# A change to a kernel

A Trainium2 kernel in raw Bass. Each change is traced through the code before it is run; then its result is given, and at the end why.

## The inputs

From the reference program:

~~~python
D_MODEL = 1024
BATCH = 1
SEQ = 512
DEPTH = 2
N_MIXERS = 4
D_FF = 2816
NORM_EPS = 1e-6
N_SUBLAYERS = 3
N_ADA = 3 * N_SUBLAYERS
POOL_WINDOWS = (2, 4, 8, 16)
POOL_GROUP = D_MODEL // len(POOL_WINDOWS)
POOL_MAX_W = max(POOL_WINDOWS)
FOX_HEADS = 16
FOX_HEAD_DIM = D_MODEL // FOX_HEADS
FOX_BLOCK = 128
S5_GROUP = 16
S5_GROUPS = D_MODEL // S5_GROUP
S5_STATE = 64
S5_DT_MIN = 1e-3
S5_DT_MAX = 1e-1
CONV_WIDTH = 3
LAYERS_PER_MIXER = tuple(len(range(m, DEPTH, N_MIXERS)) for m in range(N_MIXERS))
N_BRANCH = 4
BRANCH_WIDTH = 256
MLA_HEADS = 4
MLA_Q_LORA = 384
MLA_KV_LORA = 128
MLA_NOPE = 64
MLA_ROPE = 32
MLA_V = 64
FNET_GROUPS = 4
FNET_GROUP_DIM = 64
DIFF_HEADS = 4
DIFF_HEAD_DIM = 32
HGRN_HEADS = 4
HGRN_KEY_DIM = 64
HGRN_VAL_DIM = 64
HGRN_CHUNK = 64
D_FF_2 = -(-8 * D_MODEL // (3 * 256)) * 256
ROPE_THETA = 10000.0
Q_BLOCK = 128
EPS = 1e-6
IN_TOTAL = sum(IN_WIDTHS)
_drawn_inputs = setup_inputs
def setup_inputs(seed=0):
    out = dict(first_inputs(seed))
    for name, value in second_inputs(seed + 1).items():
        if name != "x":
            out[name + "_2"] = value
    return out
def setup_inputs(seed=0):
    import zlib
    import numpy as np
    out = dict(_drawn_inputs(seed))
    spreads = {}
    factors = {'norm_g': 3.896,
     'pool_scale': 3.194,
     'fox_q_gain': 8.0,
     'fox_k_gain': 8.0,
     'ln_mix_2': 3.004,
     'mla_g_qa_2': 8.0,
     'mla_g_kva_2': 8.0,
     'mla_g_qn_2': 8.0,
     'mla_g_kn_2': 8.0,
     'diff_g_qn_2': 8.0,
     'diff_g_kn_2': 8.0,
     'diff_g_sub_2': 33.15,
     'hgrn_g_on_2': 30.564,
     'ln_ffn_2': 4.047,
     'diff_lk2_2': 3.165}
    for name, (base, spread) in spreads.items():
        noise = np.random.default_rng([zlib.crc32(name.encode()), seed]).standard_normal(out[name].shape)
        drawn = base * np.exp(spread * noise) if base else spread * noise
        out[name] = jnp.asarray(drawn.astype(out[name].dtype))
    for name, factor in factors.items():
        out[name] = (out[name] * factor).astype(out[name].dtype)
    return out
~~~

## The kernel

This version passes the check below. Parts that the changes do not touch are left out, as marked.

~~~python
from contextlib import ExitStack
import numpy as np
import concourse.bass as bass
from concourse import mybir
F32 = mybir.dt.float32
F32R = mybir.dt.float32r
BF16 = mybir.dt.bfloat16
U8 = mybir.dt.uint8
ALU = mybir.AluOpType
ACT = mybir.ActivationFunctionType
AX = mybir.AxisListType
P = 128
S = 512
D = 1024
DC = D // P
FF = 2816
FC = FF // P
TB = S // P
LAYERS = 2
EPS = 1e-6
STAGES = 4
WORDS = 8 * P
DOWN_K = [(0, 8), (8, 8), (16, 6)]
# ... lines 24 to 29 left out
    col, at = {}, 0
# ... lines 31 to 34 left out
        col[name] = at
# ... lines 36 to 43 left out
        self.unit = 0
        self.pair = 0
        self.xchunk = 0
# ... lines 47 to 50 left out
        self.item = 0
        self.block = 0
        self.head = 0
        self.opair = 0
        self.qk = 0
        self.turn = 0
        self.split_o = 0
        self.part = 0
# ... lines 59 to 62 left out
def build(nc, A, out):
    ctx = ExitStack()
    with ctx:
        def sem(name):
            return ctx.enter_context(nc.semaphore(name))
# ... lines 68 to 78 left out
        CH = S * 4
# ... lines 80 to 89 left out
        h_hi = at("h_hi", [P, DC * S], F32R, "h")
        h_lo = at("h_lo", [P, DC * S], F32R, "h", DC * CH)
# ... lines 92 to 103 left out
        sq = at("sq", [P, 2 * S], F32, "pairs", 4 * CH)
# ... lines 105 to 114 left out
        ident, ones, blk64, blk32, rot32, rot96, mask = (
            consts[:, CONST[c]:CONST[c] + P] for c in ("ident", "ones", "blk64", "blk32", "rot32", "rot96", "mask"))
        dft = consts[:, CONST["dft"]:CONST["dft"] + 2 * P]
        negident_r = small("negident_r", 16, F32R)
        ident_bf = small("ident_bf", P, BF16)
        mask_bf = small("mask_bf", P, BF16)
# ... lines 121 to 125 left out
        nmax = small("nmax", 16)
        rsum = small("rsum", 16)
        rinv = small("rinv", 16)
# ... lines 129 to 133 left out
        eps = small("eps", 1)
        bank = [ctx.enter_context(nc.psum_tensor(f"bank{i}", [P, S], F32)) for i in range(8)]
        GATE, UP, Y, STAT, MODS = bank[0:2], bank[2:4], bank[4:6], bank[6], bank[7]
# ... lines 137 to 142 left out
        unit_done = sem("unit_done")
# ... lines 144 to 147 left out
        x_written = sem("x_written")
# ... lines 149 to 168 left out
        z_ready = sem("z_ready")
# ... lines 170 to 175 left out
        gln_ready = sem("gln_ready")
        grstd_ready = sem("grstd_ready")
        gnormed = sem("gnormed")
        score_ready = sem("score_ready")
        nmax_ready = sem("nmax_ready")
        exp_ready = sem("exp_ready")
        p_scaled = sem("p_scaled")
        turned = sem("turned")
        pt_ready = [sem("pt_ready_even"), sem("pt_ready_odd")]
        head_done = sem("head_done")
        qk_hi_ready = sem("qk_hi_ready")
# ... lines 187 to 192 stand in the diff
        cum_ready = sem("cum_ready")
        part_done = sem("part_done")
# ... lines 195 to 220 left out
        def chunk(t, i, n=1):
            if isinstance(i, int):
                return t[:, i * S:(i + n) * S]
            return t[:, bass.ds(i * S, n * S)]
# ... lines 225 to 236 left out
        def rbuf(i, rows):
            return chunk((sg, prod)[i % 4 // 2], i % 2)[0:rows]
        def wk(i, m=1):
            return work[:, i * S:(i + m) * S]
        def rk(i):
# ... lines 242 to 255 stand in the diff
            return rk((FOX_QH if kind == "q" else FOX_KH) + c % 2)
        def fox_low(kind, c):
            return rk(FOX_AT[kind] + c % 2)
        fox_cum_parts = rk(FOX_CUM + 1)
        fox_cum_high = [(wk(FOX_CUM)[0:16], fox_cum_parts[r:r + 16]) for r in (0, 64)]
        fox_cum_low = [(wk(FOX_CUM)[0:16], fox_cum_parts[0:16], fox_cum_parts[r + 32:r + 48]) for r in (0, 64)]
        o_hi = at("o_hi", [P, 8 * S], F32R, "work", 28 * CH)
        o_lo = at("o_lo", [P, 8 * S], F32R, "work", 36 * CH)
# ... lines 264 to 269 left out
        def ex(i, m=1):
            return extra[:, i * S:(i + m) * S]
# ... lines 272 to 303 left out
        def diff_attention():
            def rows(m):
# ... lines 306 to 318 left out
        LEVELS = [256, 128, 64, 32, 16, 8, 4, 2, 1, 0]
# ... lines 320 to 323 left out
        def h_scores(hp, c):
            return ex(c) if hp == 0 else (ex(4), ex(5), wk(26), wk(27))[c]
        def fox_head(h):
            r = slice((h % 2) * 64, (h % 2) * 64 + 64)
            c = h // 2
# ... lines 329 to 336 stand in the diff
                return A["ffn_w_in"][l, s], A["ffn_w_out"][l, s]
            return A["w_gate_up_2"][i - 4], A["w_down_2"][i - 4]
# ... lines 339 to 346 left out
        def _(sp):
# ... lines 348 to 357 left out
            def ada_load(m, v, back=0):
# ... lines 359 to 365 left out
                rows = A["ada_w"][n.vec // 9, k * P:(k + 1) * P]
# ... lines 367 to 483 left out
                def link(ins):
                    chain[0] += 1
                    ins.then_inc(win_ready, 1)
                    pool.wait_ge(win_ready, chain[0])
# ... lines 488 to 506 left out
        def _(act):
            n = Tally()
            def convert(rel, i=0, per=STAGES):
# ... lines 510 to 513 left out
                act.wait_ge(w_loaded[slot], 16 * (u // STAGES + 1) + 16 * (per // STAGES) * i)
                if not (isinstance(i, int) and i == 0 and u < 2):
                    act.wait_ge(unit_done, per * i + u - 1)
                nc.scalar.activation(w_hi[:, w * WORDS:(w + 1) * WORDS], stage[:, slot * WORDS:(slot + 1) * WORDS],
                                     ACT.Copy).then_inc(w_hi_ready, 1)
            def squares(d, i=0, per=0):
# ... lines 520 to 525 stand in the diff
                nc.scalar.activation(chunk(sq, d % 2), chunk(x, d + per * i), ACT.Square).then_inc(sq_ready, 1)
            def norm():
                act.wait_ge(stat_ready, n.norm + 1)
                nc.scalar.activation(rstd[:], STAT[:], ACT.Ln, scale=1.0 / D, bias=eps[:, 0:1]).then_inc(ln_ready, 1)
                act.wait_ge(ln_ready, n.norm + 1)
                nc.scalar.activation(rstd[:], rstd[:], ACT.Exp, scale=-0.5).then_inc(rstd_ready, 1)
                n.norm += 1
            def normed(shift):
                for k in range(DC):
                    e = (n.norm - 1) * DC + k
                    act.wait_ge(t_ready, e + 1)
                    nc.scalar.activation(chunk(h_hi, k), chunk(sg, k % 2), ACT.Identity,
                                         bias=shift[:, k:k + 1]).then_inc(h_hi_ready, 1)
            def ffn(i):
# ... lines 540 to 556 left out
                def step_out(j):
                    for c in range(12):
                        last = j == 1 and c == 11
# ... lines 560 to 648 left out
            def output_product(count=DC):
                for d in range(count - 1):
                    convert(d + 2)
                    squares(d)
                squares(count - 1)
                convert(count + 1)
                n.unit += count
                n.xchunk += DC
            def pool_mixer():
                act.dma_start(wk(POOL_R, 4).rearrange("p (g t) -> p g t", g=4), A["window_rc"].partition_broadcast(P)) \
                    .then_inc(rc_loaded, 16)
                for k in range(DC):
                    e = (n.norm - 1) * DC + k
                    act.wait_ge(t_ready, e + 1)
                    nc.scalar.activation(wk(POOL_H + k), chunk(sg, k % 2), ACT.Identity,
                                         bias=shift_of(1)[:, k:k + 1]).then_inc(h_hi_ready, 1)
# ... lines 665 to 675 left out
                n.unit += 4
                n.xchunk += DC
# ... lines 678 to 734 stand in the diff
                nc.scalar.activation(prod[0:16, 0:S], prod[0:16, 0:S], ACT.Exp).then_inc(gate_steps, 1)
                act.wait_ge(gate_steps, 2)
                nc.scalar.activation(prod[0:16, 0:S], prod[0:16, 0:S], ACT.Ln, bias=ones[0:16, 0:1]) \
# ... lines 738 to 770 stand in the diff
                n.square += 2 * DC
                n.block += TB * 2 * DC
                n.turn += TB * 2 * DC
                n.head += 2 * DC
                n.opair += DC
                output_product()
            def parts(dsts):
                for dst in dsts:
                    rows, cols = dst.shape
                    act.wait_ge(part_done, n.part + 1)
                    nc.scalar.activation(dst, bank[n.z % 4][0:rows, 0:cols], ACT.Copy).then_inc(z_ready, 1)
                    n.part += 1
                    n.z += 1
            def splits(srcs, oc):
                for c, src in enumerate(srcs):
                    nc.scalar.activation(chunk(o_hi, oc + c), src, ACT.Copy).then_inc(split_hi, 1)
# ... lines 787 to 832 left out
            def mix(l):
# ... lines 834 to 855 left out
                small_norms(diff_sub_norms)
                act.wait_ge(gnormed, n.item)
# ... lines 858 to 863 stand in the diff
                recurrence(0)
                recurrence(1)
# ... lines 866 to 868 left out
                def step(j):
                    for nn in range(2):
                        for c, (kind, d) in enumerate(MERGE_UNITS):
                            rel = nn * 10 + c
# ... lines 873 to 922 left out
        def _(dve):
            n = Tally()
            chain = [0]
            def link(ins):
                chain[0] += 1
                ins.then_inc(dve_chain, 1)
                dve.wait_ge(dve_chain, chain[0])
# ... lines 930 to 997 left out
            def residual(d, y, i=0, per=0):
                cd = coef[:, d + per * i:d + per * i + 1]
                nc.vector.scalar_tensor_tensor(chunk(x, d + per * i), y, cd, chunk(x, d + per * i),
                                               ALU.mult, ALU.add).then_inc(x_written, 1)
            def ffn(i, s):
# ... lines 1003 to 1035 left out
                for j in range(2):
                    for c in range(12):
                        last = j == 1 and c == 11
                        if not last:
                            convert(c + 2, j, 12)
                        if c % 3 == 2:
                            dve.wait_ge(unit_done, n.unit + 12 * j + c + 1)
                            residual(c // 3, Y[(c // 3) % 2][:], j, 4)
                        if last:
                            convert(c + 2, j, 12)
                n.unit += 3 * DC
            def converts(count):
# ... lines 1048 to 1060 stand in the diff
                q = n.square
                rows = it["rows"]
                if q >= 2:
                    dve.wait_ge(gsum_done, q - 1)
                nc.vector.tensor_tensor(chunk(sq, q % 2)[0:rows], it["srcs"][a][0:rows], it["srcs"][a][0:rows],
                                        ALU.mult).then_inc(gsq_ready, 1)
# ... lines 1067 to 1083 left out
                            ins = nc.vector.scalar_tensor_tensor(dst[0:it["rows"]], src[0:it["rows"]],
                                                                 gn[0:it["rows"]], r, ALU.mult, ALU.mult)
# ... lines 1086 to 1093 left out
            def attention(at_):
                heads, causal = at_["heads"], at_["causal"]
                mp = len(heads[0]["maps"])
                def width(b):
                    return (b + 1) * P if causal else S
                def maxima(h):
                    for a in range(mp):
                        for b in range(TB):
                            e = n.block + (h * mp + a) * TB + b
                            col = (h % 2) * 8 + a * 4 + b
                            dve.wait_ge(score_ready, e + 1)
                            nc.vector.tensor_reduce(nmax[:, col:col + 1], bank[b][:, 0:width(b)], AX.X, ALU.max,
                                                    negate=True).then_inc(nmax_ready, 1)
# ... lines 1107 to 1196 left out
                    link(nc.vector.tensor_tensor(t, bank[4 + n.rot % 2][0:r["rows"], :], r["sin"], ALU.mult))
# ... lines 1198 to 1376 left out
            def fox(s):
                def low_weights(kind, c):
                    convert(fox_unit[kind, c] + 2)
                def squared(kind, c):
                    q = 2 * c + (kind == "k")
                    dve.wait_ge(z_ready, fox_unit[kind, c] + 1)
                    if q >= 2:
                        dve.wait_ge(gsum_done, q - 1)
                    src = fox_raw(kind, c)
                    nc.vector.tensor_tensor(chunk(sq, q % 2), src, src, ALU.mult).then_inc(gsq_ready, 1)
                def normed(kind, c):
                    item = 2 * c + (kind == "k")
                    dve.wait_ge(grstd_ready, item + 1)
                    gn = sgain[:, 0:1] if kind == "q" else vec[:, VEC["fox_k"]:VEC["fox_k"] + 1]
                    nc.vector.scalar_tensor_tensor(fox_raw(kind, c), fox_raw(kind, c), gn, rbuf(item, P), ALU.mult,
                                                   ALU.mult).then_inc(gnormed, 1)
                def low(src, hi, lo):
                    dve.wait_ge(qk_hi_ready, n.qk + 1)
                    nc.vector.tensor_tensor(lo, src, hi.bitcast(F32), ALU.subtract).then_inc(qk_ready, 1)
# ... lines 1396 to 1429 stand in the diff
                dve.wait_ge(z_ready, 1)
                f, cum = wk(FOX_F)[0:16], wk(FOX_CUM)[0:16]
                link(nc.vector.tensor_scalar(f, f, vec[0:16, VEC["fox_b"]:VEC["fox_b"] + 1], None, ALU.add))
                link(nc.vector.tensor_scalar(prod[0:16, S:2 * S], f, -1.0, None, ALU.mult))
                nc.vector.tensor_tensor(prod[0:16, 0:S], f, prod[0:16, S:2 * S], ALU.min).then_inc(gate_steps, 1)
                low_weights("q", 0)
                squared("q", 0)
                dve.wait_ge(gate_steps, 3)
                link(nc.vector.scalar_tensor_tensor(f, f, 0.0, prod[0:16, 0:S], ALU.min, ALU.subtract))
# ... lines 1439 to 1478 stand in the diff
                n.square += 2 * DC
                n.block += TB * 2 * DC
                n.turn += TB * 2 * DC
# ... lines 1482 to 1488 stand in the diff
            link(nc.vector.tensor_copy(ident_bf[:], ident))
            link(nc.vector.tensor_copy(hmask[:], wk(40, 2)))
            link(nc.vector.memset(negident_r[:].bitcast(F32), 0.0))
            for r in (0, 32, 64, 96):
                link(nc.vector.tensor_scalar(negident_r[r:r + 16, :], ident[r:r + 16, r:r + 16], -1.0, None, ALU.mult))
            nc.vector.tensor_copy(mask_bf[:], mask).then_inc(consts_set, 1)
            logits = vec[:, VEC["lb"]:VEC["lb"] + 8].rearrange("p (a l c) -> p a l c", a=2, l=2)
            big = lbw[:, 0:4].rearrange("p (a c) -> p a c", a=2)
            first = lbw[:, 4:8].rearrange("p (a c) -> p a c", a=2)
# ... lines 1498 to 1539 left out
        def _(pe):
            n = Tally()
            def products(dst, rel, ks, hi, lo, first, last, i=0, per=STAGES, cols=P, col=0, more=False):
                u = n.unit + rel
                w = u % 2
                pe.wait_ge(w_lo_ready, per * i + u + 1)
                for a, k in enumerate(ks):
                    at_ = w * WORDS + a * cols + col
                    wh, wl = w_hi[:, at_:at_ + P], w_lo[:, at_:at_ + P]
                    nc.tensor.matmul(dst, wh, chunk(hi, k), start=first and a == 0, stop=False)
                    nc.tensor.matmul(dst, wh, chunk(lo, k), start=False, stop=False)
                    ins = nc.tensor.matmul(dst, wl, chunk(hi, k), start=False, stop=last and a == len(ks) - 1)
                if not more:
                    ins.then_inc(unit_done, 1)
# ... lines 1554 to 1678 left out
                    def turn(kc):
                        t = n.turn + 4 * h + kc
                        if t >= 2:
                            pe.wait_ge(pt_ready[t % 2], t // 2)
                        for b in range(kc if causal else 0, TB):
                            ins = nc.tensor.transpose(bank[4 + t % 2][:, b * P:(b + 1) * P],
                                                      at_["p"](h, 0)[:, b * S + kc * P:b * S + (kc + 1) * P], ident)
                        ins.then_inc(turned, 1)
                    def weigh(kc):
                        t = n.turn + 4 * h + kc
                        lo = kc * P if causal else 0
                        pe.wait_ge(pt_ready[t % 2], t // 2 + 1)
                        ins = nc.tensor.matmul(ob[rows:rows + 64, lo:S], heads[h]["v"][kc], at_["pt"](kc)[:, lo:S],
                                               start=kc == 0, stop=kc == TB - 1)
                        if kc == TB - 1:
                            ins.then_inc(head_done, 1)
# ... lines 1695 to 1710 left out
            def output_product(hi, lo, ready, count):
                for d in range(DC):
                    if d >= 2:
                        pe.wait_ge(x_written, n.xchunk + d - 1)
                    if d == 0:
                        for k in range(DC):
                            pe.wait_ge(ready, count + k + 1)
                            products(Y[0][:], 0, (k,), hi, lo, k == 0, k == DC - 1, col=k * P, more=k < DC - 1)
                    else:
                        products(Y[d % 2][:], d, range(DC), hi, lo, True, True)
                n.unit += DC
# ... lines 1722 to 1738 left out
                    nc.tensor.matmul(bank[4 + n.rot % 2][0:r["rows"], :], r["rot"], xc, start=True, stop=True) \
# ... lines 1740 to 1780 left out
            def mix(l):
# ... lines 1782 to 1844 left out
                def step(j):
                    for nn in range(2):
                        for c, (kind, d) in enumerate(MERGE_UNITS):
                            rel = nn * 10 + c
# ... lines 1849 to 1853 left out
                            else:
                                if isinstance(j, int) and j == 0 and rel == 1:
                                    pe.wait_ge(split_ready, n.split)
                                    pe.wait_ge(o_ready, n.opair)
                                if not (isinstance(j, int) and j == 0 and n.merge + nn * DC + d == 0):
                                    pe.wait_ge(gated_ready, 16 * j + n.merge + nn * DC + d)
                                for m in range(4):
                                    ks = (4 * j + 2 * nn, 4 * j + 2 * nn + 1)
                                    products(bank[4 + m][:], rel, ks, o_hi, o_lo, True, True, j, 20, cols=4 * P,
                                             col=m * P, more=m < 3)
                looped(pe, 2, step)
                n.unit += 40
# ... lines 1866 to 1964 stand in the diff
                n.square += 2 * DC
                n.block += TB * 2 * DC
                n.turn += TB * 2 * DC
# ... lines 1968 to 1974 stand in the diff
                if d >= 4:
                    pe.wait_ge(x_written, d - 3)
                for t in range(TB):
                    ins = nc.tensor.transpose(bank[d % 4][:, t * P:(t + 1) * P],
                                              xin[:, t * D + d * P:t * D + (d + 1) * P], ident)
# ... lines 1980 to 2015 left out
        for kind in ("ffn0", ("pool", "fox")[l], "ffn1"):
# ... lines 2017 to 2061 left out
    first = (i % 32) < 16
# ... lines 2063 to 2069 left out
    scale = (i[:, None] // 64 == i[None] // 64) / np.sqrt(64.0 * S)
# ... lines 2071 to 2086 left out
def kernel(**inputs):
# ... lines 2088 to 2094 left out
    A = {name: nc.dram_tensor(f"in_{name}", a.shape, mybir.dt.from_np(a.dtype), kind="ExternalInput").ap()
# ... lines 2096 to 2100 left out
~~~

## The check

Each version is built for the chip and then run in the instruction-level simulator with its race detector on. The run must end, and the outputs must be finite and agree with the reference within bounds. A version can fail by a data race, a semaphore race, a deadlock, NaN or inf, wrong values, a read of memory that it has not written, or a refusal by the build. The simulator fills memory that was never written with NaN and refuses most reads of bytes that still belong to an earlier tile.

## Change 1, to the kernel above

~~~diff
--- before.py
+++ after.py
@@ -187,6 +187,9 @@
         qk_ready = sem("qk_ready")
         o_hi_ready = sem("o_hi_ready")
         o_ready = sem("o_ready")
+        fox_turned = sem("fox_turned")
+        fox_pt_act = sem("fox_pt_act")
+        fox_pt_dve = sem("fox_pt_dve")
         gate_steps = sem("gate_steps")
         v_turned = sem("v_turned")
         v_ready = sem("v_ready")
@@ -242,14 +245,35 @@
             return work_r[:, i * S:(i + 1) * S]
         POOL_H, POOL_W, POOL_R, POOL_P = 0, 8, 24, 28
         POOL_Y = bank[4:6] + bank[0:4] + bank[6:8]
-        FOX_Q, FOX_QH, FOX_K, FOX_KH, FOX_V, FOX_P, FOX_T, FOX_F, FOX_CUM = 0, 2, 4, 6, 8, 10, 18, 22, 23
+        FOX_Q, FOX_QH, FOX_K, FOX_KH, FOX_V, FOX_P, FOX_F, FOX_CUM = 0, 2, 4, 6, 8, 10, 18, 19
         fox_order = [("f", 0), ("q", 0), ("k", 0), ("v", 0), ("q", 1)]
         for pair_ in range(DC - 1):
             fox_order += [("k", pair_ + 1), ("v", pair_ + 1)] + ([("q", pair_ + 2)] if pair_ + 2 < DC else [])
         fox_unit = {what: rel for rel, what in enumerate(fox_order)}
         FOX_AT = {"q": FOX_Q, "k": FOX_K, "v": FOX_V}
-        def fox_bank(rel):
-            return bank[6 + (rel % 2 if rel < 5 else 0)]
+        def fox_bank(kind, c):
+            return bank[3 if kind != "f" and c % 2 == (kind == "k") else 6]
+        FOX_PAIRS = [((1, 0), (3, 1)), ((2, 0), (2, 1)), ((3, 0), (1, 1)), ((0, 0), (0, 1))]
+        FOX_READS = [((3, 1), 2), ((3, 0), 5), ((1, 0), 6), ((1, 1), 6), ((2, 0), 7), ((0, 0), 7), ((2, 1), 8),
+                     ((0, 1), 8)]
+        def fox_scores(b, r):
+            if b == 3:
+                return bank[4 * r][:]
+            if b == 1:
+                return bank[2][:, r * 256:r * 256 + 256]
+            return bank[1 + 4 * r][:, 0:3 * P] if b == 2 else bank[1 + 4 * r][:, 3 * P:S]
+        def fox_turns(kc, r):
+            if kc == 0:
+                return bank[4 * r][:]
+            if kc == 2:
+                return bank[2][:, r * 256:r * 256 + 256]
+            return bank[1 + 4 * r][:, 0:3 * P] if kc == 1 else bank[1 + 4 * r][:, 3 * P:S]
+        def fox_pt(kc, r):
+            if kc == 2:
+                return ex(2)[:, r * 256:r * 256 + 256]
+            if kc == 0:
+                return ex(3 * r)
+            return ex(1 + 3 * r)[:, 0:3 * P] if kc == 1 else ex(1 + 3 * r)[:, 3 * P:S]
         def fox_raw(kind, c):
             return wk(FOX_AT[kind] + c % 2)
         def fox_high(kind, c):
@@ -329,8 +353,6 @@
             v = [fox_raw("v", c)[:, t * P + (h % 2) * 64:t * P + (h % 2) * 64 + 64] for t in range(TB)]
             return dict(q=(fox_high("q", c)[r], fox_low("q", c)[r]), k=(fox_high("k", c)[r], fox_low("k", c)[r]),
                         v=v, p=wk(FOX_P + 4 * (h % 2), 4))
-        def fox_pt(kc):
-            return wk(FOX_T + kc)
         def ffn_weights(i):
             if i < 4:
                 l, s = i // 2, i % 2
@@ -520,6 +542,8 @@
                 if n.norm == N_NORMS:
                     return
                 e = n.xchunk + d
+                if d + per * i == DC - 1:
+                    nc.scalar.preload_act_table_set("natural_log_exp_and_others")
                 act.wait_ge(x_written, per * i + e + 1)
                 if d + per * i >= 2:
                     act.wait_ge(ss_added, (DC - 1) * (n.xchunk // DC) + d + per * i - 1)
@@ -678,57 +702,55 @@
             def fox():
                 def evict(kind, c):
                     rel = fox_unit[kind, c]
+                    act.wait_ge(unit_done, n.unit + rel + 1)
+                    if kind != "f" and c >= 2:
+                        if kind == "v":
+                            act.wait_ge(head_done, 2 * c - 2)
+                        else:
+                            act.wait_ge(score_ready, 8 * (c - 1))
+                    rows = 16 if kind == "f" else P
+                    dst = wk(FOX_F) if kind == "f" else fox_raw(kind, c)
+                    nc.scalar.activation(dst[0:rows], fox_bank(kind, c)[0:rows, :], ACT.Copy).then_inc(z_ready, 1)
                     convert(rel + 2)
-                    act.wait_ge(unit_done, n.unit + rel + 1)
-                    if kind == "f":
-                        nc.scalar.activation(wk(FOX_F)[0:16], fox_bank(rel)[0:16, :], ACT.Copy).then_inc(z_ready, 1)
-                        return
-                    if kind == "q" and c >= 2:
-                        act.wait_ge(score_ready, TB * (2 * c - 2))
-                    if kind == "k" and c >= 2:
-                        act.wait_ge(score_ready, TB * (2 * c - 2))
-                    if kind == "v" and c >= 2:
-                        act.wait_ge(head_done, 2 * c - 2)
-                    nc.scalar.activation(fox_raw(kind, c), fox_bank(rel)[:], ACT.Copy).then_inc(z_ready, 1)
                 def inverse_root(kind, c):
                     item = 2 * c + (kind == "k")
                     act.wait_ge(gsum_done, item + 1)
                     if item >= 4:
                         act.wait_ge(gnormed, item - 3)
                     r = rbuf(item, P)
-                    nc.scalar.activation(r, bank[3][:], ACT.Ln, scale=1.0 / 64, bias=eps[:, 0:1]).then_inc(gln_ready, 1)
+                    nc.scalar.activation(r, fox_bank(kind, c)[:], ACT.Ln, scale=1.0 / 64, bias=eps[:, 0:1]) \
+                        .then_inc(gln_ready, 1)
                     act.wait_ge(gln_ready, item + 1)
                     nc.scalar.activation(r, r, ACT.Exp, scale=-0.5).then_inc(grstd_ready, 1)
                 def high(kind, c):
                     act.wait_ge(gnormed, 2 * c + (kind == "k") + 1)
                     if c >= 2:
-                        act.wait_ge(score_ready, TB * (2 * c - 2))
+                        act.wait_ge(score_ready, 8 * (c - 1))
                     nc.scalar.activation(fox_high(kind, c), fox_raw(kind, c), ACT.Copy).then_inc(qk_hi_ready, 1)
                 def turned_v(c):
                     act.wait_ge(v_turned, c + 1)
-                    nc.scalar.activation(fox_raw("v", c), bank[3][:], ACT.Copy).then_inc(v_ready, 1)
-                def exps(h):
-                    if h >= 2:
-                        act.wait_ge(turned, 4 * (h - 1))
-                    for b in range(TB):
-                        e = h * TB + b
+                    nc.scalar.activation(fox_raw("v", c), fox_bank("v", c)[:], ACT.Copy).then_inc(v_ready, 1)
+                def exps(c):
+                    if c:
+                        act.wait_ge(fox_turned, 5 * c)
+                    for i, ((b, r), _) in enumerate(FOX_READS):
                         width = (b + 1) * P
-                        col = (h % 2) * 8 + b
-                        act.wait_ge(nmax_ready, e + 1)
-                        nc.scalar.activation(fox_head(h)["p"][:, b * S:b * S + width], bank[e % 3][:, 0:width], ACT.Exp,
+                        col = r * 4 + b
+                        act.wait_ge(nmax_ready, 8 * c + i + 1)
+                        nc.scalar.activation(wk(FOX_P + 4 * r, 4)[:, b * S:b * S + width], fox_scores(b, r), ACT.Exp,
                                              bias=nmax[:, col:col + 1],
                                              accum_out=rsum[:, col:col + 1]).then_inc(exp_ready, 1)
-                def copies(h):
-                    for kc in (0, 2):
-                        t = 4 * h + kc
-                        act.wait_ge(turned, t + 1)
-                        if h:
-                            act.wait_ge(head_done, h)
-                        nc.scalar.activation(fox_pt(kc)[:, kc * P:S], bank[4 + t % 2][:, kc * P:S], ACT.Copy) \
-                            .then_inc(pt_ready[0], 1)
-                    if h % 2:
-                        act.wait_ge(head_done, h + 1)
-                        nc.scalar.activation(chunk(o_hi, h // 2), bank[7][:], ACT.Copy).then_inc(o_hi_ready, 1)
+                def copies(c):
+                    if c:
+                        act.wait_ge(head_done, 2 * c)
+                    for r in range(2):
+                        act.wait_ge(fox_turned, 5 * c + r + 1)
+                        nc.scalar.activation(fox_pt(0, r), fox_turns(0, r), ACT.Copy).then_inc(fox_pt_act, 1)
+                    act.wait_ge(fox_turned, 5 * c + 5)
+                    nc.scalar.activation(ex(2), bank[2][:], ACT.Copy).then_inc(fox_pt_act, 1)
+                def split_out(c):
+                    act.wait_ge(head_done, 2 * c + 2)
+                    nc.scalar.activation(chunk(o_hi, c), bank[7][:], ACT.Copy).then_inc(o_hi_ready, 1)
                 evict("f", 0)
                 evict("q", 0)
                 act.wait_ge(gate_steps, 1)
@@ -738,33 +760,34 @@
                     .then_inc(gate_steps, 1)
                 evict("k", 0)
                 inverse_root("q", 0)
-                evict("v", 0)
                 inverse_root("k", 0)
-                turned_v(0)
                 high("q", 0)
                 for cum in fox_cum_high:
                     split_high(cum_ready, 1, *cum)
+                evict("v", 0)
                 high("k", 0)
                 evict("q", 1)
-                exps(0)
-                inverse_root("q", 1)
+                turned_v(0)
                 for c in range(DC):
-                    exps(2 * c + 1)
-                    if c + 1 < DC:
+                    more = c + 1 < DC
+                    if more:
+                        inverse_root("q", c + 1)
+                    exps(c)
+                    if more:
+                        high("q", c + 1)
                         evict("k", c + 1)
-                    copies(2 * c)
-                    if c + 1 < DC:
-                        high("q", c + 1)
                         inverse_root("k", c + 1)
+                        high("k", c + 1)
+                        if c + 2 == DC:
+                            copies(c)
                         evict("v", c + 1)
-                        turned_v(c + 1)
-                        high("k", c + 1)
-                        exps(2 * c + 2)
+                    if c + 2 != DC:
+                        copies(c)
                     if c + 2 < DC:
                         evict("q", c + 2)
-                    copies(2 * c + 1)
-                    if c + 2 < DC:
-                        inverse_root("q", c + 2)
+                    if more:
+                        turned_v(c + 1)
+                    split_out(c)
                 n.unit += len(fox_order)
                 n.z += len(fox_order)
                 n.item += 2 * DC
@@ -858,6 +881,7 @@
                 splits([wk(DIFF_O + c) for c in range(2)], 4)
                 project([(wk(c), P) for c in range(4)])
                 project([(wk(c), P) for c in range(4, 10)], ACT.Sigmoid)
+                nc.scalar.preload_act_table_set("natural_log_exp_and_others")
                 act.wait_ge(f_ready, l + 1)
                 nc.scalar.activation(wk(H_F, 4), wk(H_F, 4), ACT.Ln).then_inc(lnf_ready, 1)
                 parts([token_rows(H_V, t) for t in range(TB)])
@@ -1048,13 +1072,13 @@
                 for c in range(count):
                     convert(c + 2)
                 n.unit += count
-            def output_product():
+            def output_product(dsts=[Y[d % 2] for d in range(DC)]):
                 for d in range(DC - 1):
                     convert(d + 2)
                     dve.wait_ge(unit_done, n.unit + d + 1)
-                    residual(d, Y[d % 2][:])
+                    residual(d, dsts[d][:])
                 dve.wait_ge(unit_done, n.unit + DC)
-                residual(DC - 1, Y[(DC - 1) % 2][:])
+                residual(DC - 1, dsts[DC - 1][:])
                 convert(DC + 1)
                 n.unit += DC
             def square(it, a):
@@ -1396,34 +1420,30 @@
                     n.qk += 1
                 def low_of(kind, c):
                     low(fox_raw(kind, c), fox_high(kind, c), fox_low(kind, c))
-                def maxima(h):
-                    for b in range(TB):
-                        e = h * TB + b
-                        col = (h % 2) * 8 + b
-                        dve.wait_ge(score_ready, e + 1)
-                        nc.vector.tensor_reduce(nmax[:, col:col + 1], bank[e % 3][:, 0:(b + 1) * P], AX.X, ALU.max,
-                                                negate=True).then_inc(nmax_ready, 1)
-                def normalise(h):
-                    col = (h % 2) * 8
-                    dve.wait_ge(exp_ready, (h + 1) * TB)
-                    link(nc.vector.reciprocal(rinv[:, col:col + 4], rsum[:, col:col + 4]))
-                    for b in range(TB):
-                        p = fox_head(h)["p"][:, b * S:b * S + (b + 1) * P]
-                        nc.vector.tensor_scalar(p, p, rinv[:, col + b:col + b + 1], None, ALU.mult) \
-                            .then_inc(p_scaled, 1)
-                def copies(h):
-                    for kc in (1, 3):
-                        t = 4 * h + kc
-                        dve.wait_ge(turned, t + 1)
-                        if h:
-                            dve.wait_ge(head_done, h)
-                        nc.vector.tensor_copy(fox_pt(kc)[:, kc * P:S], bank[4 + t % 2][:, kc * P:S]) \
-                            .then_inc(pt_ready[1], 1)
-                    if h % 2:
-                        c = h // 2
-                        dve.wait_ge(o_hi_ready, c + 1)
-                        nc.vector.tensor_tensor(chunk(o_lo, c), bank[7][:], chunk(o_hi, c).bitcast(F32),
-                                                ALU.subtract).then_inc(o_ready, 1)
+                def maxima(c, first, last):
+                    for i, ((b, r), scored) in enumerate(FOX_READS):
+                        if first <= i < last:
+                            col = r * 4 + b
+                            dve.wait_ge(score_ready, 8 * c + scored)
+                            nc.vector.tensor_reduce(nmax[:, col:col + 1], fox_scores(b, r), AX.X, ALU.max,
+                                                    negate=True).then_inc(nmax_ready, 1)
+                def normalise(c):
+                    dve.wait_ge(exp_ready, 8 * c + 8)
+                    link(nc.vector.reciprocal(rinv[:, 0:8], rsum[:, 0:8]))
+                    for (b, r), _ in FOX_READS:
+                        p = wk(FOX_P + 4 * r, 4)[:, b * S:b * S + (b + 1) * P]
+                        col = r * 4 + b
+                        nc.vector.tensor_scalar(p, p, rinv[:, col:col + 1], None, ALU.mult).then_inc(p_scaled, 1)
+                def copies(c):
+                    if c:
+                        dve.wait_ge(head_done, 2 * c)
+                    for r in range(2):
+                        dve.wait_ge(fox_turned, 5 * c + r + 3)
+                        nc.vector.tensor_copy(ex(1 + 3 * r), bank[1 + 4 * r][:]).then_inc(fox_pt_dve, 1)
+                def split_out(c):
+                    dve.wait_ge(o_hi_ready, c + 1)
+                    nc.vector.tensor_tensor(chunk(o_lo, c), bank[7][:], chunk(o_hi, c).bitcast(F32),
+                                            ALU.subtract).then_inc(o_ready, 1)
                 link(nc.vector.tensor_scalar(sgain[:, 0:1], vec[:, VEC["fox_q"]:VEC["fox_q"] + 1], 64.0 ** -0.5, None,
                                              ALU.mult))
                 low_weights("f", 0)
@@ -1439,40 +1459,40 @@
                 link(nc.vector.memset(prod[0:16, S:2 * S], 1.0))
                 link(nc.vector.memset(fox_cum_parts.bitcast(F32), 0.0))
                 nc.vector.tensor_tensor_scan(cum, prod[0:16, S:2 * S], f, 0.0, ALU.mult, ALU.add).then_inc(cum_ready, 1)
+                squared("k", 0)
                 low_weights("k", 0)
-                squared("k", 0)
                 normed("q", 0)
-                low_weights("v", 0)
                 normed("k", 0)
                 low_of("q", 0)
                 for cum in fox_cum_low:
                     low(*cum)
+                low_weights("v", 0)
                 low_of("k", 0)
+                squared("q", 1)
                 low_weights("q", 1)
-                squared("q", 1)
-                maxima(0)
-                normed("q", 1)
                 for c in range(DC):
-                    normalise(2 * c)
-                    maxima(2 * c + 1)
-                    if c + 1 < DC:
+                    more = c + 1 < DC
+                    maxima(c, 0, 2)
+                    if more:
+                        normed("q", c + 1)
+                    maxima(c, 2, 8)
+                    if more:
+                        squared("k", c + 1)
+                    normalise(c)
+                    if more:
                         low_weights("k", c + 1)
-                        squared("k", c + 1)
-                    copies(2 * c)
-                    if c + 1 < DC:
                         low_of("q", c + 1)
                         normed("k", c + 1)
+                        low_of("k", c + 1)
+                        if c + 2 == DC:
+                            copies(c)
                         low_weights("v", c + 1)
-                        low_of("k", c + 1)
-                    normalise(2 * c + 1)
-                    if c + 1 < DC:
-                        maxima(2 * c + 2)
+                    if c + 2 != DC:
+                        copies(c)
                     if c + 2 < DC:
+                        squared("q", c + 2)
                         low_weights("q", c + 2)
-                        squared("q", c + 2)
-                    copies(2 * c + 1)
-                    if c + 2 < DC:
-                        normed("q", c + 2)
+                    split_out(c)
                 n.unit += len(fox_order)
                 n.z += len(fox_order)
                 n.item += 2 * DC
@@ -1482,7 +1502,7 @@
                 n.head += 2 * DC
                 n.opair += DC
                 coefficients(s)
-                output_product()
+                output_product([bank[3], bank[6]] + [Y[d % 2] for d in range(2, DC)])
             link(nc.vector.memset(zero[:], 0.0))
             link(nc.vector.memset(eps[:], EPS))
             dve.wait_ge(consts_loaded, 48)
@@ -1866,99 +1886,109 @@
                 n.merge += 32
                 output_product(m_hi, m_lo, m_ready, DC * l)
             def fox():
-                def unit(kind, c):
-                    rel = fox_unit[kind, c]
-                    pe.wait_ge(z_ready, rel - 1 if rel < 5 else rel)
-                    products(fox_bank(rel)[:], rel, range(DC), h_hi, h_lo, True, True)
+                def unit(kind, c, k0=0, k1=DC):
+                    if k0 == 0:
+                        if kind == "k":
+                            pe.wait_ge(v_ready, c) if c else pe.wait_ge(z_ready, 1)
+                        elif kind == "v":
+                            pe.wait_ge(gln_ready, 2 * c + 1)
+                        else:
+                            pe.wait_ge(gln_ready, 2 * c)
+                    products(fox_bank(kind, c)[:], fox_unit[kind, c], range(k0, k1), h_hi, h_lo, k0 == 0, k1 == DC,
+                             col=k0 * P, more=k1 < DC)
                 def stat(kind, c):
                     item = 2 * c + (kind == "k")
                     pe.wait_ge(gsq_ready, item + 1)
-                    if item:
-                        pe.wait_ge(gln_ready, item)
-                    if kind == "q" and c:
-                        pe.wait_ge(v_ready, c)
-                    nc.tensor.matmul(bank[3][:], blk64, chunk(sq, item % 2), start=True, stop=True) \
+                    nc.tensor.matmul(fox_bank(kind, c)[:], blk64, chunk(sq, item % 2), start=True, stop=True) \
                         .then_inc(gsum_done, 1)
                 def turn_v(c):
                     pe.wait_ge(z_ready, fox_unit["v", c] + 1)
-                    pe.wait_ge(gln_ready, 2 * c + 2)
                     for t in range(TB):
-                        ins = nc.tensor.transpose(bank[3][:, t * P:(t + 1) * P], fox_raw("v", c)[:, t * P:(t + 1) * P],
-                                                  ident)
+                        ins = nc.tensor.transpose(fox_bank("v", c)[:, t * P:(t + 1) * P],
+                                                  fox_raw("v", c)[:, t * P:(t + 1) * P], ident)
                     ins.then_inc(v_turned, 1)
-                def scores(h):
-                    if h % 2 == 0:
-                        pe.wait_ge(qk_ready, 4 + h)
-                    head = fox_head(h)
-                    for b in range(TB):
-                        e = h * TB + b
-                        width = (b + 1) * P
-                        if e >= 3:
-                            pe.wait_ge(exp_ready, e - 2)
-                        q_hi, q_lo = (part[:, b * P:(b + 1) * P] for part in head["q"])
-                        k_hi, k_lo = (part[:, 0:width] for part in head["k"])
-                        dst = bank[e % 3][:, 0:width]
-                        nc.tensor.matmul(dst, q_hi, k_hi, start=True, stop=False)
-                        nc.tensor.matmul(dst, q_hi, k_lo, start=False, stop=False)
-                        nc.tensor.matmul(dst, q_lo, k_hi, start=False, stop=False)
-                        r = h % 2 * 64
-                        minus = negident_r[r:r + 48, h:h + 1].to_broadcast([48, P])
-                        nc.tensor.matmul(dst, minus, fox_cum_parts[r:r + 48, 0:width], start=False, stop=False)
-                        nc.tensor.matmul(bank[e % 3][:, b * P:width], ident_bf[:], mask_bf[:], start=False, stop=True) \
-                            .then_inc(score_ready, 1)
-                def outputs(h):
-                    pe.wait_ge(p_scaled, (h + 1) * TB)
-                    head = fox_head(h)
-                    rows = (h % 2) * 64
-                    c = h // 2
-                    def turn(kc):
-                        t = 4 * h + kc
-                        if t >= 2:
-                            pe.wait_ge(pt_ready[t % 2], t // 2)
-                        for b in range(kc, TB):
-                            ins = nc.tensor.transpose(bank[4 + t % 2][:, b * P:(b + 1) * P],
-                                                      head["p"][:, b * S + kc * P:b * S + (kc + 1) * P], ident)
-                        ins.then_inc(turned, 1)
-                    def weigh(kc):
-                        t = 4 * h + kc
-                        pe.wait_ge(pt_ready[t % 2], t // 2 + 1)
-                        ins = nc.tensor.matmul(bank[7][rows:rows + 64, kc * P:S], head["v"][kc],
-                                               fox_pt(kc)[:, kc * P:S], start=kc == 0, stop=kc == TB - 1)
-                        if kc == TB - 1:
-                            ins.then_inc(head_done, 1)
-                    if h % 2 == 0:
-                        pe.wait_ge(v_ready, c + 1)
-                        if c:
-                            pe.wait_ge(o_ready, c)
-                    turn(0)
-                    for kc in range(1, TB):
-                        turn(kc)
-                        weigh(kc - 1)
-                    weigh(TB - 1)
-                first_pair([bank[6][:], bank[7][:]], (16, P))
-                unit("k", 0)
+                def scores(c):
+                    pe.wait_ge(qk_ready, 4 + 2 * c)
+                    def term(b, r, t):
+                        dst, width = fox_scores(b, r), (b + 1) * P
+                        at_ = slice(r * 64, r * 64 + 64)
+                        q_hi, q_lo = (part[at_, b * P:(b + 1) * P] for part in (fox_high("q", c), fox_low("q", c)))
+                        k_hi, k_lo = (part[at_, 0:width] for part in (fox_high("k", c), fox_low("k", c)))
+                        if t == 0:
+                            nc.tensor.matmul(dst, q_hi, k_hi, start=True, stop=False)
+                        elif t == 1:
+                            nc.tensor.matmul(dst, q_hi, k_lo, start=False, stop=False)
+                        elif t == 2:
+                            nc.tensor.matmul(dst, q_lo, k_hi, start=False, stop=False)
+                        elif t == 3:
+                            h = 2 * c + r
+                            minus = negident_r[r * 64:r * 64 + 48, h:h + 1].to_broadcast([48, P])
+                            nc.tensor.matmul(dst, minus, fox_cum_parts[r * 64:r * 64 + 48, 0:width], start=False,
+                                             stop=False)
+                        else:
+                            nc.tensor.matmul(dst[:, b * P:width], ident_bf[:], mask_bf[:], start=False, stop=True) \
+                                .then_inc(score_ready, 1)
+                    for pair in FOX_PAIRS:
+                        if pair[1] == (1, 1):
+                            pe.wait_ge(score_ready, 8 * c + 1)
+                        for t in range(5):
+                            for b, r in pair:
+                                term(b, r, t)
+                def turns(c):
+                    pe.wait_ge(p_scaled, 8 * c + 8)
+                    for kcs in ((0,), (1, 3), (2,)):
+                        for r in range(2):
+                            for kc in kcs:
+                                for b in range(kc, TB):
+                                    p = wk(FOX_P + 4 * r + b)[:, kc * P:(kc + 1) * P]
+                                    ins = nc.tensor.transpose(fox_turns(kc, r)[:, (b - kc) * P:(b - kc + 1) * P], p,
+                                                              ident)
+                            if kcs != (2,) or r:
+                                ins.then_inc(fox_turned, 1)
+                def weigh(c):
+                    pe.wait_ge(v_ready, c + 1)
+                    if c:
+                        pe.wait_ge(o_ready, c)
+                    for kc in (0, 1, 3, 2):
+                        for r in range(2):
+                            if kc == 1:
+                                pe.wait_ge(fox_pt_dve, 2 * c + r + 1)
+                            elif kc != 3:
+                                pe.wait_ge(fox_pt_act, 3 * c + (3 if kc else r + 1))
+                            rows = slice(r * 64, r * 64 + 64)
+                            v = fox_raw("v", c)[:, kc * P + r * 64:kc * P + r * 64 + 64]
+                            ins = nc.tensor.matmul(bank[7][rows, kc * P:S], v, fox_pt(kc, r), start=kc == 0,
+                                                   stop=kc == 2)
+                            if kc == 2:
+                                ins.then_inc(head_done, 1)
+                first_pair([fox_bank("f", 0)[:], fox_bank("q", 0)[:]], (16, P))
+                unit("k", 0, 0, 5)
                 stat("q", 0)
-                unit("v", 0)
+                unit("k", 0, 5)
+                unit("v", 0, 0, 5)
                 stat("k", 0)
+                unit("v", 0, 5)
+                unit("q", 1)
                 turn_v(0)
-                unit("q", 1)
-                scores(0)
                 stat("q", 1)
-                for c in range(DC):
-                    scores(2 * c + 1)
-                    if c + 1 < DC:
-                        unit("k", c + 1)
-                    outputs(2 * c)
-                    if c + 1 < DC:
-                        stat("k", c + 1)
-                        unit("v", c + 1)
-                        turn_v(c + 1)
-                        scores(2 * c + 2)
+                for c in range(DC - 1):
+                    scores(c)
+                    unit("k", c + 1)
+                    unit("v", c + 1, 0, 5)
+                    stat("k", c + 1)
                     if c + 2 < DC:
-                        unit("q", c + 2)
-                    outputs(2 * c + 1)
+                        unit("v", c + 1, 5)
+                        unit("q", c + 2, 0, 4)
+                        turns(c)
+                        unit("q", c + 2, 4)
+                    else:
+                        turns(c)
+                        unit("v", c + 1, 5)
+                    turn_v(c + 1)
+                    weigh(c)
                     if c + 2 < DC:
                         stat("q", c + 2)
+                scores(DC - 1)
                 n.unit += len(fox_order)
                 n.z += len(fox_order)
                 n.item += 2 * DC
@@ -1968,7 +1998,22 @@
                 n.head += 2 * DC
                 n.opair += DC
                 n.qk += 2 * DC + 2
-                output_product(o_hi, o_lo, o_ready, 0)
+                early = (bank[3], bank[6])
+                pe.wait_ge(v_ready, DC)
+                for d in range(2):
+                    for k in range(DC - 1):
+                        pe.wait_ge(o_ready, k + 1)
+                        products(early[d][:], d, (k,), o_hi, o_lo, k == 0, False, col=k * P, more=True)
+                turns(DC - 1)
+                weigh(DC - 1)
+                pe.wait_ge(o_ready, DC)
+                for d in range(2):
+                    products(early[d][:], d, (DC - 1,), o_hi, o_lo, False, True, col=(DC - 1) * P)
+                for d in range(2, DC):
+                    if d >= 4:
+                        pe.wait_ge(x_written, n.xchunk + d - 1)
+                    products(Y[d % 2][:], d, range(DC), o_hi, o_lo, True, True)
+                n.unit += DC
             pe.wait_ge(consts_loaded, 48)
             pe.wait_ge(x_loaded, 16)
             for d in range(DC):
~~~

### Trace

1. The hunks in order.
 - Three semaphores are added: `fox_turned`, `fox_pt_act`, `fox_pt_dve`.
 - The layout drops `FOX_T`, moves `FOX_F`/`FOX_CUM` to work chunks 18/19, makes `fox_bank` return bank 3 or 6, and adds `fox_scores`, `fox_turns`, `fox_pt` over banks 0, 1, 2, 4, 5 and ex(0..4).
 - The Scalar side gains two `preload_act_table_set` calls; `evict`, `exps`, `copies`, `split_out` and their order are rewritten.
 - The Vector side rewrites `maxima`, `normalise`, `copies`, `split_out`, and `output_product` takes destinations.
 - The Tensor side rewrites `unit`, `stat`, `scores`, `turns`, `weigh` and the tail.

2. Bank map. `fox_bank`: f is 6; q even c 3, odd 6, since `c % 2 == (kind == "k")` is 0 == False; k even is 6, odd is 3; v follows q. Scores: b3 fills bank 0 / 4; b2 takes 384 columns and b0 128 of bank 1 / 5; b1 takes halves of bank 2. Bank 7 holds the output. All widths fit 512 columns.

3. Can two open groups share a bank and quadrant? Every score group opens with `start=True`, and the Trainium skill on PSUM says `first_mm` clears the whole bank's written bits in the quadrants written. Pair 1 is b1 r0 (bank 2) with b3 r1 (bank 4). Pair 2 is b2 r0 (bank 1) and b2 r1 (bank 5). Pair 3 is b3 r0 (bank 0) and b1 r1 (bank 2, after (1,0) closed). Pair 4 is b0 r0 (bank 1) and b0 r1 (bank 5), after b2 closed. No pair shares a bank. Before (1,1), `pe.wait_ge(score_ready, 8 * c + 1)` is on the same engine and cheap. This closes.

4. Row tiles into one bank: r0 uses SBUF rows 0–63, r1 rows 64–127. The PSUM page warns that different row tiles must not write one bank together. Only bank 2 has r0 then r1, and the wait covers it: (1,0) is the first to increment. Its final mask matmul uses all 128 rows. Within one group, `minus` has 48 rows from 0 or 64, then the 128-row mask; the old code did the same in one bank in order.

5. Reader against writer in a bank. `FOX_READS` says when each score may be read: (3,1) after 2 (bank 4 alone); (3,0) after 5 (bank 0); bank 2's two after 6; bank 1's b2 and b0 after 7; bank 5's after 8. Increments run (1,0)=1, (3,1)=2, (2,0)=3, (2,1)=4, (3,0)=5, (1,1)=6, (0,0)=7, (0,1)=8. Each agrees with the last writer of the bank. Vector and Scalar on one bank: bank 2's items are reads 2 and 3. `maxima` i=2 increments `nmax_ready` to 3, Scalar then exps bank 2 half 0 while Vector reads bank 2 half 1. That is two engines reading one bank and quadrant with nothing ordering them. Likewise i=4, 5 in bank 1: order is (2,0), (0,0), (2,1), (0,1); bank 5 too.

6. Is that a collision? `exps` waits `nmax_ready >= 8 * c + i + 1`. For i=2, Scalar waits 3; Vector's i=3 follows i=2 at once and reads bank 2 columns 256–511. Scalar's exp (1,0) reads bank 2 columns 0–255. If Scalar reaches it at that moment the two overlap. Scalar has to do exp (3,1) with 512 columns and (3,0) with 512 columns first, each about 0.8 ns per element plus 280, so it usually lags; but no wait says so. The skill's PSUM page says read against read by VectorE and ScalarE raises `PSUM_COLLISION`. Whether the race detector counts two reads as a conflict is not shown by the printed code.

7. Do the passing lines show such pairs? The old `maxima(h)` read `bank[e % 3]`, distinct per block, so no evidence there. In the old `copies(h)` Vector waits for `o_hi_ready` before it reads bank 7. In the new `copies`, Scalar copies banks 0, 4, 2 and Vector 1, 5: kept apart. The author kept writers and readers apart per bank, and serialised Scalar against Vector there by bank. Reads in `maxima` remain the open spot. By the measured rates, Vector's lead is two 512-wide reductions' worth: maximum i=0 ends at T; Scalar's exp 0 spans T to T+0.7 µs. Vector's i=1 waits `score_ready` 5, so exp 1 begins after it. Then `normed("q", c+1)` sits between i=1 and i=2 on Vector, about 0.65 µs, with exp 1 lasting about 0.7. Max i=2 and i=3 are 256 wide, about 0.4 µs each. Exp 2 begins when exp 1 ends and max 2 is done, roughly when max 3 runs. Overlap in time is quite possible.

8. Transposes. `turns(c)` waits `p_scaled >= 8c+8`, which follows all exps, so banks 0, 1, 2, 4, 5 are read out. Increments: kc0 r0 1, r1 2, kcs (1,3) r0 3, r1 4, kc2 both 5. Scalar waits 5c+1, 5c+2, 5c+5; Vector 5c+3, 5c+4. `exps(c)` rewriting p waits `fox_turned` 5c. All agree. Columns: kc1 uses 3 blocks at 0–383, kc3 one at 384; kc2 two per half; kc0 four.

9. Next scores overwrite banks 0, 1, 2, 4, 5. Scores(c+1) waits `qk_ready` at its start, but comes after weigh(c), which waits `fox_pt_act` 3c+3 and `fox_pt_dve` 2c+2, so all copies finished. `fox_pt_act` increments: r0, r1, ex(2) make 3 per c. Rewriting ex waits `head_done` 2c. Closed.

10. `weigh` output in bank 7: kc0 starts over the full 512 columns, rows 0–63 or 64–127, separate quadrants. Order 0, 1, 3, 2 with `stop` at kc 2. `o_ready` c guards bank 7. v and pt contract 128 rows; the operands match ex(0..4). ex(4) for r=1 kc1/kc3 is `ex(1 + 3)`; ex(3) kc0 r1. Five chunks; `h_scores` uses ex(5), so the tensor has at least six.

11. Bank 3/6 rotation. unit k(c) waits `v_ready` c: v(c-1) shares parity with k(c): q/v even 3, k odd 3. Right. unit v(c) waits `gln_ready` 2c+1: q(c)'s Ln is item 2c. unit q(c) waits `gln_ready` 2c: k(c-1)'s Ln, item 2c-1, bank of k(c-1) equals bank of q(c). Right. stat q(c) overwrites the raw product in the same bank after `gsq_ready`, which follows `z_ready`. turn_v likewise. k(0) waits `z_ready` 1 for f in bank 6.

12. Deadlock trial, c=0. Tensor: f, q0, k0 part, stat q0, k0, v0 part (needs gln 1), stat k0, v0, q1 (gln 2), turn_v, stat q1, scores 0 (qk 4). Scalar: evict f, q, gates, evict k, inverse roots q and k, high q, cum, evict v, high k, evict q1, turned_v. Vector: squared k, normed q, k, lows with the hi counts in order q, cum, cum, k. `low_weights("v", 0)` converts unit 5's low half; its slot waits on unit progress. `convert(rel+2)` on Scalar follows the evict, so unit rel is done; Tensor needs w_hi of rel+2 only afterwards. k1 is unit 5, its weights come from evict v (unit 3). Good.
 Loop c: Tensor scores, k1, v1 part, stat k1, v1, q2 part, turns. v1 part needs gln 3, inverse_root("q",1) before exps. q2 needs gln 4: inverse_root k1 needs gsum 4 and `gnormed` 0. Tensor's v1 unit (6) needs weights from evict q1; q2 (7) from evict k1. k2 (8) from evict v1. These come earlier. `high(k,1)` needs Vector `normed` k, placed after `normalise`. Fine. Scalar evict v1 waits `head_done` only for c>=2: v(2) needs head_done 2, weigh(0): earlier.
 At c=6: copies(6) precedes evict v7; Tensor does turns(6) then the rest of v7. v7 needs weights converted by evict q7 at c=5. Consistent.

13. Tail: units after v7 are output 0 and 1, whose weights come from evict k7 and evict v7. `early` bank 3 and 6: v7 and q7 in 6, k7 in 3; `v_ready` 8 covers both. Vector residual takes `[bank[3], bank[6]]`, then Y; d=2 writes bank 4 after weigh(7) waited all pt copies; d=4 waits `x_written` for d-2. First use of d=2 needs conversion after unit 0 done. Two open groups, banks 3 and 6, separate.

14. The remaining edge: `preload_act_table_set` is a builder call whose definition is not printed; Ln, Exp, Square and Copy are expected in that set. `exps` rewrites `rsum` for c+1 while `normalise` c has finished, since `fox_turned` follows `p_scaled`. `nmax` rewriting by maxima(c+1) follows `normalise`'s `exp_ready`. `hi` rewriting waits `score_ready` 8(c-1); low rewriting follows the hi wait. fox_raw q(c+2) evict waits `score_ready`, low_of long done.

15. Weighing. Semaphore counts, banks and order close. The riskiest spot is Vector and Scalar reading banks 2, 1 and 5 together with no wait between them: `maxima` i=3 against exp i=2. The skill calls that a collision on the chip, and the check names a PSUM bank conflict. The kernel's author separated every other pair by bank, yet a detector that orders only conflicting writes would let the reads pass. The forecast leans to a pass, with the bank conflict as the principal risk.

Verdict before the run: it passes the check (chance of passing: 62 in 100).

### Result

The version failed with a data race.

~~~text
PsumBankConflict: PSUM bank conflict (core 0): Activation READ(bank2) and the earlier DVE READ(bank2) both use PSUM bank 2, partitions 0-31, and nothing orders them: the earlier instruction is DVE instruction #808 and engine Activation is only synchronized with DVE instructions through #807.
Prior Instruction I-7080 : DVE TensorReduce wait:S[score_ready]>=6 out=[dt.float32@nmax_77_set+5:[[16, 128], [1, 1]]] in=[dt.float32@bank2_set+256:[[512, 128], [1, 256]]] op=AluOpType.max axis=AxisListType.X negate=True  update:S[nmax_ready]++1
Current Instruction I-2959 : ACT Activation wait:S[nmax_ready]>=3 out=[dt.float32@work_54_set+5632:[[22528, 128], [1, 256]], dt.float32@rsum_78_set+1:[[16, 128], [1, 1]]] in=[dt.float32@bank2_set:[[512, 128], [1, 256]], dt.float32@nmax_77_set+1:[[16, 128], [1, 1]], 1, 0] func=ActivationFunctionType.Exp  update:S[exp_ready]++1
~~~

## Trying a fix

Trace steps 5 and 6 found it: `maxima` i=3 (`score_ready` >= 6, bank2+256) against exp i=2 (`nmax_ready` >= 3, bank2). Each exp must wait for its bank's last maximum: counts 4, 4, 6, 6, 8, 8 for i=2 to 7, mending banks 1 and 5 too.

~~~diff
--- before.py
+++ after.py
@@ -737,5 +737,5 @@
                         width = (b + 1) * P
                         col = r * 4 + b
-                        act.wait_ge(nmax_ready, 8 * c + i + 1)
+                        act.wait_ge(nmax_ready, 8 * c + (i + 1 if i < 2 else i // 2 * 2 + 2))
                         nc.scalar.activation(wk(FOX_P + 4 * r, 4)[:, b * S:b * S + width], fox_scores(b, r), ACT.Exp,
                                              bias=nmax[:, col:col + 1],
~~~

Both Vector reads of banks 2, 1 and 5 now precede the first Scalar read of that bank; banks 4 and 0 hold one score each and keep their counts. No deadlock follows: the later maxima need only `score_ready` and the `normed` whose inverse root stands before `exps`. The counts end at 8c+8, which Vector reaches. The remaining risk is a second fault in the transposes, the left-out layout of `extra`, or the output tail, hidden because the run stopped early. Chance of passing: 77 in 100.

The patched version deadlocked.

~~~text
DeadlockException: Deadlock detected!
simulate(): machine quiescent with 53 timeline(s) still parked — deadlock:
  core 0 I-1200: parked on SemWait { wait: SyncWait { sync_type: semaphore, id: 107, ant_name: Some("w_hi_ready"), wait_mode: sem_ge_imm, wait_value: Some(319), wait_reg: None }, receive_overhead_ns: 0 }
  core 0 I-16187: parked on DeviceAcquire { device: Engine { engine: PE, component: WAIT_STAGE }, role: OTHER, parts: DeviceParts { mask: 65535, mode: 0 } }
  core 0 I-16187: parked on SemWait { wait: SyncWait { sync_type: semaphore, id: 164, ant_name: Some("pt_ready_even"), wait_mode: sem_ge_imm, wait_value: Some(32), wait_reg: None }, receive_overhead_ns: 29 }
  core 0 I-16188: parked on DeviceAcquire { device: Engine { engine: PE, component: WAIT_STAGE }, role: OTHER, parts: DeviceParts { mask: 65535, mode: 0 } }
[cut]
~~~

### A second try, on top of the first

The bank conflict is gone; the first try's cause held, and a deadlock that it hid now shows. I-16187 waits `pt_ready_even` >= 32. Change 1 deletes the fox `pt_ready` increments (likewise `turned`), replacing them with `fox_pt_act`, `fox_pt_dve` and `fox_turned`, yet each engine's fox tail keeps `n.turn += TB * 2 * DC`, which is 64. The later attention's `turn(kc)` takes t = n.turn + 4 * h + kc, and at t = 64 waits `pt_ready[0]` for t // 2 = 32 increments that nobody makes. The `w_hi_ready` wait likely follows from that stop; the message is cut. A repair must drop the stale tally on Scalar, Vector and Tensor together. Fox still supplies `n.block`'s 64, `n.head`'s 16 and `n.opair`'s 8, so those stay.

~~~diff
--- before.py
+++ after.py
@@ -794,5 +794,4 @@
                 n.square += 2 * DC
                 n.block += TB * 2 * DC
-                n.turn += TB * 2 * DC
                 n.head += 2 * DC
                 n.opair += DC
@@ -1499,5 +1498,4 @@
                 n.square += 2 * DC
                 n.block += TB * 2 * DC
-                n.turn += TB * 2 * DC
                 n.head += 2 * DC
                 n.opair += DC
@@ -1995,5 +1993,4 @@
                 n.square += 2 * DC
                 n.block += TB * 2 * DC
-                n.turn += TB * 2 * DC
                 n.head += 2 * DC
                 n.opair += DC
~~~

With the tally at 0, the first two turns skip their wait and every later one counts from the attention's own copies; parity is unchanged, since 64 is even. The left-out Scalar and Vector waits on `turned` likely use `n.turn` as well, so all three engines move together. The risk is that banks 4 and 5, now unguarded at the first two turns, depended on that wait, or that a later part hides another fault. Chance of passing: 83 in 100.

The patched version passed the check.

The last run confirms both repairs together; the patched version was not run on a chip. The patch cures both faults: each Exp waits for the last reduction in its bank, and `n.turn` no longer counts turns that fox stopped signalling. It gives up only the overlap of an Exp with the second reduction of its bank. What the tries said of left-out waits on `turned` was a guess. That banks 4 and 5 need no `pt_ready` wait at the first two turns rests on the passing run, since the code between fox and that attention is left out.

## Why change 1 failed

The bank rule decides the first fault: on the Trainium skill's PSUM page, ScalarE and VectorE reads of one bank and quadrant at the same time, disjoint columns included, raise `PSUM_COLLISION`, mostly with wrong data. A chip would be harmed wherever the two overlap. Before the change, `bank[e % 3]` gave neighbouring blocks different banks, and `pe.wait_ge(exp_ready, e - 2)` held each bank's reuse until its Exp had read.

The second fault is one of counting: a tally used as a wait's base must match the increments that the earlier code makes on that semaphore. The removed `copies(h)` made 32 on each half of `pt_ready`, matching the old tally.

The trace in hindsight. Steps 5 and 6 found the pair and quoted the skill's rule. Step 15 kept it as the principal risk but discounted it: "a detector that orders only conflicting writes would let the reads pass" assumed a laxer checker, though the PSUM page includes reads against reads. Two more of its statements are false: the printed check does not name a PSUM bank conflict, and not every other pair is separated by bank, since both engines read bank 7 in `split_out`, ordered by `o_hi_ready`. Step 7's timing estimate orders nothing, and the step itself ends with overlap being possible.

Step 15's "Semaphore counts, banks and order close" is also false. The trace checked the new semaphores inside fox, and step 12's deadlock trial stopped there. It never compared the unchanged tail tallies with the increments that the change removed, so the stale `n.turn`, which stops the later attention, went unseen.

The bank 1 and bank 5 pairs that step 5 adds are real too; the patched version orders them with counts 6 and 8.

To carry over. When a change packs several blocks into one PSUM bank, check that a wait counted per block covers every other engine's access to the same quadrants of that bank, reads of disjoint columns included. An unordered pair found that way should decide the forecast, whatever the estimated timing. When a change replaces a semaphore, also recount every tally that later code uses as the base of a wait on the old one.
